# A change to a kernel

A Trainium2 kernel in raw Bass. Each change is traced through the code before it is run; then its result is given, and at the end why.

## The inputs

From the reference program:

~~~python
D_MODEL = 1024
BATCH = 1
SEQ = 512
DEPTH = 2
N_META = 16
BLOCK_Q = 128
N_HEADS_SB = 8
N_HEADS_FOX = 8
HEAD_DIM = D_MODEL // (N_HEADS_SB + N_HEADS_FOX)
D_SB = N_HEADS_SB * HEAD_DIM
D_FOX = N_HEADS_FOX * HEAD_DIM
D_IN_ATTN = 3 * D_SB + 3 * D_FOX + N_HEADS_FOX
D_FF = 2816
POOL_WINDOWS = (2, 4, 8, 16)
N_POOL_GROUPS = len(POOL_WINDOWS)
POOL_GROUP = D_MODEL // N_POOL_GROUPS
RMS_EPS = 1e-6
N_EVEN = (DEPTH + 1) // 2
N_ODD = DEPTH // 2
kernel_name = "hybrid_stickbreak_fox_pool_macaron"
_drawn_inputs = setup_inputs
def setup_inputs(seed: int = 0) -> dict:
    key = jax.random.key(seed)
    ks = jax.random.split(key, 20)
    f32 = jnp.float32
    nrm = lambda k, shp, s: jax.random.normal(k, shp, f32) * s
    return {
        "x": nrm(ks[0], (BATCH, SEQ, D_MODEL), 1.0),
        "meta_tokens": nrm(ks[1], (N_META, D_MODEL), 1.0),
        "g_ffn1": 1.0 + nrm(ks[2], (DEPTH, D_MODEL), 0.02),
        "w_ffn1_in": nrm(ks[3], (DEPTH, D_MODEL, 2 * D_FF), D_MODEL ** -0.5),
        "w_ffn1_out": nrm(ks[4], (DEPTH, D_FF, D_MODEL), D_FF ** -0.5),
        "g_mix": 1.0 + nrm(ks[5], (DEPTH, D_MODEL), 0.02),
        "g_ffn2": 1.0 + nrm(ks[6], (DEPTH, D_MODEL), 0.02),
        "w_ffn2_in": nrm(ks[7], (DEPTH, D_MODEL, 2 * D_FF), D_MODEL ** -0.5),
        "w_ffn2_out": nrm(ks[8], (DEPTH, D_FF, D_MODEL), D_FF ** -0.5),
        "w_attn_in": nrm(ks[9], (N_EVEN, D_MODEL, D_IN_ATTN), D_MODEL ** -0.5),
        "b_forget": 2.0 + nrm(ks[10], (N_EVEN, N_HEADS_FOX), 0.1),
        "w_attn_out": nrm(ks[11], (N_EVEN, D_SB + D_FOX, D_MODEL), (D_SB + D_FOX) ** -0.5),
        "w_pool": nrm(ks[12], (N_ODD, N_POOL_GROUPS, POOL_GROUP, POOL_GROUP), POOL_GROUP ** -0.5),
        "pool_scale": 1.0 + nrm(ks[13], (N_ODD, D_MODEL), 0.02),
        "g_final": 1.0 + nrm(ks[14], (D_MODEL,), 0.02),
    }
def setup_inputs(seed=0):
    import zlib
    import numpy as np
    out = dict(_drawn_inputs(seed))
    spreads = {}
    factors = {'g_ffn1': 4.646,
     'g_mix': 3.177,
     'g_ffn2': 5.957,
     'b_forget': 49.592,
     'pool_scale': 18.685,
     'g_final': 8.22}
    for name, (base, spread) in spreads.items():
        noise = np.random.default_rng([zlib.crc32(name.encode()), seed]).standard_normal(out[name].shape)
        drawn = base * np.exp(spread * noise) if base else spread * noise
        out[name] = __import__('jax').numpy.asarray(drawn.astype(out[name].dtype))
    for name, factor in factors.items():
        out[name] = (out[name] * factor).astype(out[name].dtype)
    return out
~~~

## The kernel

This version passes the check below. Parts that the changes do not touch are left out, as marked.

~~~python
import concourse.bass as bass
from concourse import mybir
from contextlib import ExitStack
import numpy as np
F32 = mybir.dt.float32
F32R = mybir.dt.float32r
ACT = mybir.ActivationFunctionType
ALU = mybir.AluOpType
AXX = mybir.AxisListType.X
P = 128
D = 1024
DK = D // P
META = 16
SEQ = 512
T = META + SEQ
HALF = T // 2
FF = 2816
FT = FF // P
BLOCKS = [8, 8, 6]
HD = 64
NH = 8
SCALE = HD ** -0.5
WINDOWS = (2, 4, 8, 16)
EPS = 1e-6
RING = 4
UNIT = 8 * P
AHEAD = 2
QT = 5
MASKED = -3.0e38
BAND = P + max(WINDOWS) - 1
STEPS = 8
G_FFN1, G_MIX, G_FFN2, G_FINAL, G_POOL = (0, 1), (2, 3), (4, 5), 6, 7
class Phase:
    def __init__(self, kind, n0, t0, x0, s0, xg0, gain, which, layer, last, swapped):
        self.kind, self.n0, self.t0, self.x0, self.s0, self.xg0 = kind, n0, t0, x0, s0, xg0
        self.gain, self.which, self.layer, self.last, self.swapped = gain, which, layer, last, swapped
        self.blocks = []
# ... lines 38 to 62 left out
def trunk(nc, x, meta_tokens, g_ffn1, w_ffn1_in, w_ffn1_out, g_mix, g_ffn2, w_ffn2_in, w_ffn2_out,
          w_attn_in, b_forget, w_attn_out, w_pool, pool_scale, g_final, out):
    PHASES, UNITS = plan()
# ... lines 66 to 68 left out
    with ctx:
        def sb(name, shape, dt=F32, at=ctx):
            return at.enter_context(nc.sbuf_tensor(name, shape, dt))
        def sem(name):
            return ctx.enter_context(nc.semaphore(name))
# ... lines 74 to 119 left out
        stats = sb("stats", [P, 3, 4], F32, late)
        turned_p = [sb(f"turned_p{i}", [P, QT, P], F32, late) for i in range(2)]
        first_probs = sb("first_probs", [P, META], F32, late)
# ... lines 123 to 128 left out
        stick = spare[6]
        probs = [sq, spare[7]]
        fg, fg_abs, fg_sum, fg_neg, fg_one = (t[0:NH, 0:T] for t in (sb_q[0], sb_k[0], sb_q[1], sb_k[1], fx_q[0]))
        c_dram = nc.dram_tensor("c_dram", [2, NH, T], F32).ap()
        B = ((b0_hi, b0_lo), (b1_hi, b1_lo))
        psum = [ctx.enter_context(nc.psum_tensor(f"pair{i}", [P, 2, 512], F32)) for i in range(4)]
# ... lines 135 to 177 left out
        FINAL_X = PHASES[-1].x0
        def xg_base(ph):
            return ph.xg0
# ... lines 181 to 188 left out
        first_masked, first_max, first_exp, first_inv, first_p, first_zero, stick_tail = (sem(n) for n in (
            "first_masked first_max first_exp first_inv first_p first_zero stick_tail").split())
# ... lines 191 to 193 left out
        def halves(ph_last):
            if ph_last:
                return [(0, 0, SEQ, META)]
            return [(0, 0, HALF, 0), (1, 0, HALF, HALF)]
        def pair_of(i, last=False):
            return psum[i][:, 0, :] if last else psum[i][:, :, 0:HALF]
        def tok(ap, last=False):
            return ap[:, META:T] if last else ap.rearrange("p (a b) -> p a b", a=2)
        def stick_tile(g):
            s = g % 4
            k0 = (3 - s) * P
            return k0, max(k0, META), T - max(k0, META)
        def stick_cols(g):
            return stick_tile(g)[2] + (2 * META if g % 4 == 0 else 0)
        def z_psum(g):
            return psum[0][:, g % 2, :]
        def fox_tile(g):
            return META + (g % 4) * P, 2 * META + P - META + (g % 4) * P
        def s_psum(g):
            return psum[1][:, 0, :] if g % 2 == 0 else psum[2][:, :, :].rearrange("p a b -> p (a b)")
        FIRST_S = 384
        FIRST_T = 2 * P
        o_main = psum[3]
        o_first = psum[1][:, 1, 0:2 * META].rearrange("p (a b) -> p a b", a=2)
        def count_ge(eng, sem_, count, apart=False):
            if isinstance(count, int) and count <= 0:
                return
            if apart:
                wait_apart(eng, sem_, count)
            else:
                eng.wait_ge(sem_, count)
        def steps(eng, step, drain):
            for g in range(STEPS):
                step(0, g, True)
            with eng.Fori(1, NH // 2) as hp:
                for g in range(STEPS):
                    step(hp, g, False)
            drain()
        def before(hp, g, lag, first):
            if g >= lag:
                return hp, g - lag
            return None if first else (hp - 1, g - lag + STEPS)
        def v_bank(r):
            bank = r + 3 if r < QT else 6 + (r + 1) % 2
            return psum[bank // 2][:, bank % 2, :]
        def v_turned_out(eng, r, copy):
            kind, jt = r // QT, r % QT
            _, kn = key_tile(jt)
            eng.wait_ge(vt_turned, r + 1)
            if jt == QT - 1:
                eng.wait_ge(v_pad, 1)
            copy(v_tok[0:kn, kind, jt, :], v_bank(r)[0:kn, :]).then_inc(vt_odd if r % 2 else vt_even, 1)
        def key_tile(jt):
            return jt * P, min(P, T - jt * P)
        def stage_heads(sp, ph):
            def stage_qk(hp, e):
                rows = slice(HD * e, HD * (e + 1))
                head = 2 * hp + e
                def put(dst, src):
                    sp.dma_start(dst, src).then_inc(staged[e], 16)
                put(sb_q[e][:, :], qkv[rows, bass.ds(hp, 1), :].rearrange("p a t -> p (a t)"))
                put(sb_k[e][:, 0:T], qkv[rows, bass.ds(hp + 4, 1), :].rearrange("p a t -> p (a t)"))
                put(fx_q[e][0:HD, :], qkv[rows, bass.ds(hp + 12, 1), :].rearrange("p a t -> p (a t)"))
                put(fx_k[e][0:HD, :], qkv[rows, bass.ds(hp + 16, 1), :].rearrange("p a t -> p (a t)"))
                put(fx_q[e][HD + 1:HD + 2, :], c_dram[0, bass.ds(head, 1), :])
                put(fx_k[e][HD:HD + 1, :], c_dram[1, bass.ds(head, 1), :])
            def stage_v(hp, e):
                for kind in range(2):
                    sp.dma_start(head_v[e][:, kind, :, :],
                                 v_tok[:, kind, :, bass.ds((2 * hp + e) * HD, HD)]).then_inc(staged_v[e], 16)
            sp.wait_ge(drained, ph.n0 + 20)
            sp.wait_ge(c_stored, 32)
            sp.wait_ge(aug_ones, 6)
            stage_qk(0, 0)
            stage_qk(0, 1)
            sp.wait_ge(vt_even, QT)
            sp.wait_ge(vt_odd, QT)
            stage_v(0, 0)
            stage_v(0, 1)
            with sp.Fori(1, 4) as hp:
                for e in range(2):
                    sp.wait_ge(fx_pv, STEPS * (hp - 1) + 4 * (e + 1))
                    stage_qk(hp, e)
                    stage_v(hp, e)
        def o_tile(t, hp, kind):
            return t[:, bass.ds(hp + 4 * kind, 1), META:T].rearrange("p a t -> p (a t)")
        def o_firsts(t, hp):
            return t[:, :, :].rearrange("p (a b) t -> p a b t", a=2)[:, :, bass.ds(hp, 1), 0:META].rearrange(
                "p a b t -> p a (b t)")
        def attn_pe(pe, ph, product, sums, X, A):
            def group(i, first=False):
                for j in range(4):
# ... lines 286 to 304 left out
            def turn_v(r):
                kind, jt = r // QT, r % QT
                t0, kn = key_tile(jt)
                if r < 4:
                    pe.wait_ge(drained, ph.n0 + 22 + (r + 1) // 2)
                elif r >= QT:
                    pe.wait_ge(vt_odd if r % 2 else vt_even, (r - 2) // 2 + 1)
                for a in range(4):
                    mm = nc.tensor.transpose(v_bank(r)[0:kn, a * P:(a + 1) * P],
                                             qkv[:, 12 * kind + 8 + a, t0:t0 + kn], ident[:, :])
                mm.then_inc(vt_turned, 1)
            for r in range(QT):
                turn_v(r)
            def scores(hp, g):
                e, s, c = g // 4, g % 4, STEPS * hp + g
                k0, q0, nq = stick_tile(g)
                count_ge(pe, w_done, c - 1)
                if s == 0:
                    pe.wait_ge(staged[e], 96 * hp + 96)
                z = z_psum(g)
                mm = nc.tensor.matmul(z[:, 0:nq], sb_k[e][:, k0:k0 + P], sb_q[e][:, q0:T], start=True, stop=True)
                if s == 0:
                    nc.tensor.matmul(z[:, nq:nq + META], sb_k[e][:, SEQ:SEQ + P], sb_q[e][:, SEQ:T],
                                     start=False, stop=True, skip_group_check=True)
                    mm = nc.tensor.matmul(z[:, nq + META:nq + 2 * META], sb_k[e][:, 0:P], sb_q[e][:, 0:META],
                                          start=False, stop=True, skip_group_check=True)
                mm.then_inc(z_done, 1)
                q0, nk = fox_tile(g)
                count_ge(pe, pt_out, c - 1)
                sc = s_psum(g)
                for c0, c1 in ((0, min(nk, 512)), (512, nk)):
                    if c1 > c0:
                        mm = nc.tensor.matmul(sc[:, c0:c1], fx_q[e][:, q0:q0 + P], fx_k[e][:, c0:c1],
                                              start=True, stop=True)
                if s == 0:
                    mm = nc.tensor.matmul(sc[:, FIRST_S:FIRST_S + META], fx_q[e][:, 0:P], fx_k[e][:, 0:META],
                                          start=True, stop=True)
                mm.then_inc(s_done, 1)
            def turn(hp, g):
                e, s, c = g // 4, g % 4, STEPS * hp + g
                k0, q0, nq = stick_tile(g)
                z = z_psum(g)
                pe.wait_ge(sp_masked, c + 1)
                pe.wait_ge(stick_ready, c + 1)
                nc.tensor.matmul(z[:, 0:stick_cols(g)], neg_tri[:, :], softplus[g % 2][:, 0:stick_cols(g)],
                                 start=False, stop=True, skip_group_check=True)
                if s == 0:
                    later, c0 = softplus[g % 2][:, nq:nq + META], P
                else:
                    later, c0 = stick[:, k0 + P:T], k0 + P - q0
                nc.tensor.matmul(z[:, c0:nq], neg_ones[:, :], later, start=False, stop=True,
                                 skip_group_check=True).then_inc(sticks_done, 1)
                q0, nk = fox_tile(g)
                pe.wait_ge(p_done, c + 1)
                sc = s_psum(g)
                for b in range(s + 2):
                    c1 = min(b * P + P, T)
                    mm = nc.tensor.transpose(sc[0:c1 - b * P, b * P:b * P + P], probs[g % 2][:, b * P:c1], ident[:, :])
                if s == 0:
                    pe.wait_ge(first_p, 2 * hp + e + 1)
                    mm = nc.tensor.transpose(sc[0:META, FIRST_T:FIRST_T + P], first_probs[:, :], ident[:, :])
                mm.then_inc(p_turned, 1)
            def values(hp, g):
                e, s, c = g // 4, g % 4, STEPS * hp + g
                k0, q0, nq = stick_tile(g)
                rows = slice(HD * e, HD * (e + 1))
                w = weight[g % 2]
                if g == 0:
                    count_ge(pe, o_split, 3 * hp)
                if s == 0:
                    pe.wait_ge(staged_v[e], 32 * hp + 32)
                pe.wait_ge(w_masked, c + 1)
                mm = nc.tensor.matmul(o_main[rows, 0, q0 - META:SEQ], head_v[e][:, 0, 3 - s, :], w[:, 0:nq],
                                      start=(s == 0), stop=True, skip_group_check=True)
                if s == 0:
                    nc.tensor.matmul(o_main[rows, 0, SEQ - META:SEQ], head_v[e][:, 0, QT - 1, :], w[:, nq:nq + META],
                                     start=False, stop=True, skip_group_check=True)
                    mm = nc.tensor.matmul(o_first[rows, 0, :], head_v[e][:, 0, 0, :], w[:, nq + META:nq + 2 * META],
                                          start=True, stop=True)
                mm.then_inc(sb_pv, 1)
                pe.wait_ge(pt_out, c + 1)
                q0, nk = fox_tile(g)
                for b in range(s + 2):
                    kb = min(P, nk - b * P)
                    mm = nc.tensor.matmul(o_main[rows, 1, q0 - META:q0 - META + P], head_v[e][0:kb, 1, b, :],
                                          turned_p[g % 2][0:kb, b, :], start=(b == 0), stop=(b == s + 1),
                                          skip_group_check=True)
                if s == 0:
                    mm = nc.tensor.matmul(o_first[rows, 1, :], head_v[e][0:META, 1, 0, :], first_turned[0:META, :],
                                          start=True, stop=True)
                mm.then_inc(fx_pv, 1)
            def pe_step(hp, g, first):
                v, t = before(hp, g, 3, first), before(hp, g, 1, first)
                if v is not None and g != 3:
                    values(*v)
                if first and g == 1:
                    for r in range(QT, 2 * QT):
                        turn_v(r)
                    pe.wait_ge(vt_odd, 1)
                    pe.wait_ge(vt_even, 2)
                scores(hp, g)
                if t is not None:
                    turn(*t)
                if g == 3:
                    if first:
                        pe.wait_ge(vt_even, QT)
                        pe.wait_ge(vt_odd, QT)
                    values(*v)
            def pe_drain():
                last = NH // 2 - 1
                values(last, 5)
                turn(last, 7)
                values(last, 6)
                values(last, 7)
            steps(pe, pe_step, pe_drain)
            n1 = ph.n0 + 24
            pe.wait_ge(o_split, 3 * NH // 2)
            with pe.Fori(0, 2) as i:
                for j in range(4):
                    product(n1 + 4 * i + j, j, DK, X, False)
        def attn_act(act, ph, split, tail, root, X, A):
# ... lines 426 to 436 left out
            act.wait_ge(fg_act, 2)
            nc.scalar.activation(fg_abs, fg_abs, ACT.Ln, bias=1.0).then_inc(fg_act, 1)
            with act.Fori(1, 6) as i:
                for j in range(4):
# ... lines 441 to 443 left out
            def copy(dst, src):
                return nc.scalar.activation(dst, src, ACT.Copy)
            for r in range(1, QT, 2):
                v_turned_out(act, r, copy)
            def act_step(hp, g, first):
                s, c = g % 4, STEPS * hp + g
                if g == 3 and not first:
                    o_upper(hp - 1)
                b = log1p[g % 2][:, 0:stick_cols(g)]
                act.wait_ge(z_done, c + 1)
                count_ge(act, sp_done, c - 1)
                nc.scalar.activation(b, z_psum(g)[:, 0:stick_cols(g)], ACT.Abs).then_inc(abs_done, 1)
                act.wait_ge(abs_done, c + 1)
                nc.scalar.activation(b, b, ACT.Exp, scale=-1.0).then_inc(exp_done, 1)
                q0, nk = fox_tile(g)
                act.wait_ge(max_done, c + 1)
                if s == 0:
                    act.wait_ge(first_max, 2 * hp + g // 4 + 1)
                count_ge(act, p_turned, c - 1)
                nc.scalar.activation(probs[g % 2][:, 0:nk], s_psum(g)[:, 0:nk], ACT.Exp, bias=stats[:, g % 2, 0:1],
                                     accum_out=stats[:, g % 2, 1:2]).then_inc(p_exp, 1)
                act.wait_ge(exp_done, c + 1)
                nc.scalar.activation(b, b, ACT.Ln, bias=1.0).then_inc(ln_done, 1)
                if s == 0:
                    nc.scalar.activation(first_probs[0:META, :], s_psum(g)[0:META, FIRST_S:FIRST_S + META], ACT.Exp,
                                         bias=stats[0:META, 2, 0:1], accum_out=stats[0:META, 2, 1:2]).then_inc(first_exp, 1)
                if first and g == 0:
                    for r in range(QT, 2 * QT, 2):
                        v_turned_out(act, r, copy)
                t = before(hp, g, 1, first)
                if t is not None:
                    stick_weight(*t)
            def stick_weight(hp, g):
                c = STEPS * hp + g
                act.wait_ge(sticks_done, c + 1)
                count_ge(act, sb_pv, c - 1)
                nc.scalar.activation(weight[g % 2][:, 0:stick_cols(g)], z_psum(g)[:, 0:stick_cols(g)],
                                     ACT.Exp).then_inc(w_done, 1)
            def o_upper(hp):
                wait_apart(act, fx_pv, STEPS * hp + STEPS)
                for kind in range(2):
                    nc.scalar.activation(o_tile(X[0], hp, kind), o_main[:, kind, :], ACT.Copy).then_inc(o_hi, 1)
                nc.scalar.activation(o_firsts(X[0], hp), o_first, ACT.Copy).then_inc(o_hi, 1)
            def act_drain():
                stick_weight(NH // 2 - 1, 7)
                o_upper(NH // 2 - 1)
# ... lines 490 to 499 left out
        def attn_dve(dve, ph, split, tail, inverse, X, A):
            dve.wait_ge(wf_split, 1)
            nc.vector.tensor_tensor(wf_lo[:, :, :], wf_raw[:, :, :], wf_hi[:, :, :], ALU.subtract).then_inc(wf_split, 1)
            def group(i, first=False):
                for j in range(4):
# ... lines 505 to 517 left out
                    if first and j == 0:
                        dve.wait_ge(fg_step, 1)
                        nc.vector.tensor_scalar(fg, fg, bf_col[:, 0:1], None, ALU.add).then_inc(fg_step, 1)
                        nc.vector.memset(fg_one, 1.0).then_inc(fg_step, 1)
            group(0, True)
# ... lines 523 to 525 left out
            dve.wait_ge(fg_step, 4)
            nc.vector.tensor_tensor_scan(fg_sum, fg_one, fg, 0.0, ALU.mult, ALU.add).then_inc(fg_step, 1)
            dve.wait_ge(fg_step, 5)
            nc.vector.tensor_scalar(fg_neg, fg_sum, -1.0, None, ALU.mult).then_inc(fg_step, 1)
            with dve.Fori(1, 6) as i:
                group(i)
            for r in range(0, QT, 2):
                v_turned_out(dve, r, nc.vector.tensor_copy)
            def dve_step(hp, g, first):
# ... lines 535 to 538 left out
                sc = s_psum(g)
                dve.wait_ge(s_done, c + 1)
                diag = sc[:, q0:q0 + P]
                nc.vector.tensor_tensor(diag, diag, causal[:, :], ALU.add).then_inc(s_masked, 1)
                if s == 0:
                    diag = sc[0:META, FIRST_S:FIRST_S + META]
                    nc.vector.tensor_tensor(diag, diag, causal[0:META, 0:META], ALU.add).then_inc(first_masked, 1)
                dve.wait_ge(s_masked, c + 1)
                nc.vector.tensor_reduce(stats[:, g % 2, 0:1], sc[:, 0:nk], AXX, ALU.max, negate=True).then_inc(max_done, 1)
                if s == 0:
                    dve.wait_ge(first_masked, 2 * hp + e + 1)
                    nc.vector.tensor_reduce(stats[0:META, 2, 0:1], diag, AXX, ALU.max, negate=True).then_inc(first_max, 1)
                dve.wait_ge(p_exp, c + 1)
                nc.vector.reciprocal(stats[:, g % 2, 2:3], stats[:, g % 2, 1:2]).then_inc(p_inv, 1)
                w = stick_cols(g)
                dve.wait_ge(ln_done, c + 1)
                nc.vector.scalar_tensor_tensor(softplus[g % 2][:, 0:w], z_psum(g)[:, 0:w], 0.0, log1p[g % 2][:, 0:w],
                                               ALU.max, ALU.add).then_inc(sp_done, 1)
                dve.wait_ge(p_inv, c + 1)
                p = probs[g % 2][:, 0:nk]
                nc.vector.tensor_scalar(p, p, stats[:, g % 2, 2:3], None, ALU.mult).then_inc(p_done, 1)
                if s == 0:
                    dve.wait_ge(first_exp, 2 * hp + e + 1)
                    nc.vector.reciprocal(stats[0:META, 2, 2:3], stats[0:META, 2, 1:2]).then_inc(first_inv, 1)
                    dve.wait_ge(first_inv, 2 * hp + e + 1)
                    nc.vector.tensor_scalar(first_probs[0:META, :], first_probs[0:META, :], stats[0:META, 2, 2:3], None,
                                            ALU.mult).then_inc(first_p, 1)
                t = before(hp, g, 1, first)
                if t is not None:
                    fox_turned(*t)
                if first and g == 0:
                    for r in range(QT + 1, 2 * QT, 2):
                        v_turned_out(dve, r, nc.vector.tensor_copy)
                    dve.wait_ge(vt_turned, 2 * QT)
                count_ge(dve, sticks_done, c)
                if s == 0:
                    nc.vector.memset(stick, 0.0).then_inc(stick_ready, 1)
                else:
                    _, q1, nq = stick_tile(g - 1)
                    dve.wait_ge(sp_masked, c)
                    if s == 1:
                        nc.vector.tensor_tensor(stick[:, SEQ:T], stick[:, SEQ:T], softplus[(g - 1) % 2][:, nq:nq + META],
                                                ALU.add).then_inc(stick_tail, 1)
                        dve.wait_ge(stick_tail, 2 * hp + e + 1)
                    nc.vector.tensor_tensor(stick[:, q1:T], stick[:, q1:T], softplus[(g - 1) % 2][:, 0:nq],
                                            ALU.add).then_inc(stick_ready, 1)
            def fox_turned(hp, g):
                s, c = g % 4, STEPS * hp + g
                dve.wait_ge(p_turned, c + 1)
                count_ge(dve, fx_pv, c - 1)
                src = s_psum(g)
                if s == 0:
                    nc.vector.tensor_copy(first_turned[0:META, :], src[0:META, FIRST_T:FIRST_T + META])
                if s == 3:
                    nc.vector.tensor_copy(turned_p[g % 2][0:META, 4, :], src[0:META, 4 * P:5 * P])
                full = min(s + 2, 4)
                nc.vector.tensor_copy(turned_p[g % 2][:, 0:full, :],
                                      src[:, 0:full * P].rearrange("p (b q) -> p b q", q=P)).then_inc(pt_out, 1)
            def o_lower(hp):
                for kind in range(2):
                    dve.wait_ge(o_hi, 3 * hp + kind + 1)
                    nc.vector.tensor_tensor(o_tile(X[1], hp, kind), o_main[:, kind, :], o_tile(X[0], hp, kind),
                                            ALU.subtract).then_inc(o_split, 1)
                dve.wait_ge(o_hi, 3 * hp + 3)
                nc.vector.tensor_tensor(o_firsts(X[1], hp), o_first, o_firsts(X[0], hp), ALU.subtract).then_inc(o_split, 1)
            def dve_drain():
                fox_turned(NH // 2 - 1, 7)
                o_lower(NH // 2 - 1)
# ... lines 607 to 609 left out
            with dve.Fori(0, 2) as i:
                for j in range(4):
# ... lines 612 to 616 left out
                    hm = tok(h[:, m, :])
                    nc.vector.tensor_tensor(hm, pair_of(j), hm, ALU.add).then_inc(drained, 1)
                    if j < 3:
                        split(n + AHEAD + 1, (j + AHEAD + 1) % RING)
                    dve.wait_ge(drained, n + 1)
                    tail(m, ph.x0 + m, ph.xg0 + m, A, ph.gain, 0)
        def wait_apart(eng, sem_, count):
            if not isinstance(count, int):
                count = eng.to_reg(count)
            eng.wait_ge(consts, 8)
            eng.wait_ge(sem_, count)
        def splits_of(first, j):
            return [[3, 4], [4], [], []][j] if first else [AHEAD]
        def z_pair(a):
            return (a + 1) % 4
        @block.sync
        def _(sp):
            def fetch_x(c):
                cols = slice(c * 2 * P, (c + 1) * 2 * P)
                sp.dma_start(x_in[:, :, cols], x[0, :, cols].rearrange("(a p) d -> p a d", p=P)).then_inc(x_landed[c], 16)
            fetch_x(0)
            sp.dma_start(meta_in[:, :], meta_tokens).then_inc(meta_landed, 16)
            def strip(w, r0, nk, c0, width=P):
                return w[r0:r0 + nk * P, bass.ds(c0, width)].rearrange("(k p) c -> p k c", p=P)
            def dst(j, nk, width=P):
                return raw[j][:, 0:nk * width].rearrange("p (k c) -> p k c", c=width)
            def fetch_to(n, j, nk, src, width=P):
                if not isinstance(n, int) or n >= RING:
                    sp.wait_ge(lo_ready, n - RING + 1)
                sp.dma_start(dst(j, nk, width), src).then_inc(landed[j], 16)
            for ph in PHASES:
                if ph.kind == "ffn":
                    wi, wo = w_in[ph.which][ph.layer], w_out[ph.which][ph.layer]
                    for n0, t0, f0, nf in ph.blocks:
                        def in_group(i):
                            for j in range(4):
                                if isinstance(i, int) and n0 == 0 and j == 3:
                                    for c in range(1, 4):
                                        fetch_x(c)
                                c = (f0 + 2 * i + j // 2) * P + (j % 2) * FF
                                fetch_to(n0 + 4 * i + j, j, DK, strip(wi, 0, DK, c))
# ... lines 658 to 664 left out
                elif ph.kind == "attn":
                    sp.dma_start(wf_raw[:, :, :], w_attn_in[0, :, 6 * SEQ:6 * SEQ + NH].rearrange("(k p) c -> p k c", p=P))\
                      .then_inc(fg_landed, 16)
                    sp.dma_start(bf_col[:, :], b_forget.rearrange("l h -> h l")).then_inc(fg_landed, 16)
                    with sp.Fori(0, 6) as i:
                        for j in range(4):
# ... lines 671 to 679 left out
            for t in range(SEQ // P):
                for half, done in ((0, y_first), (1, y_second)):
                    cols = slice(half * 512, (half + 1) * 512)
                    sp.wait_ge(done, t + 1)
                    sp.dma_start(out[0, t * P:(t + 1) * P, cols], y_out[:, t, cols]).then_inc(y_stored, 16)
            sp.wait_ge(y_stored, 32 * (SEQ // P))
        def land_wait(eng, n, j):
            eng.wait_ge(landed[j], (n - j) * (16 // RING) + 16)
        @block.scalar
        def _(act):
# ... lines 690 to 694 left out
            def split(n, j):
                if isinstance(n, int) and n >= UNITS:
                    return
                land_wait(act, n, j)
                if not isinstance(n, int) or n >= RING:
                    act.wait_ge(unit_done, n - RING + 1)
                nc.scalar.activation(w_hi[j][:, :], raw[j][:, :], ACT.Copy).then_inc(hi_ready, 1)
            def tail(m, x1, X, gain, lo):
                v = h[:, m, lo:T]
                if gain is not None:
                    nc.scalar.activation(X[0][:, m, lo:T], v, ACT.Copy,
                                         scale=gains[:, gain * DK + m:gain * DK + m + 1] if isinstance(m, int)
                                         else gains[:, bass.ds(m + gain * DK, 1)]).then_inc(xg_hi_ready, 1)
                elif lo:
                    nc.scalar.activation(y_gained[:, m * SEQ:(m + 1) * SEQ], v, ACT.Copy,
                                         scale=gains[:, G_FINAL * DK + m:G_FINAL * DK + m + 1]).then_inc(scaled, 1)
                wait_apart(act, sq_added, x1)
                nc.scalar.activation(sq[:, lo:T], v, ACT.Square).then_inc(sq_ready, 1)
            def root(s, last):
                act.wait_ge(sums_done, s + 1)
                lo = META if last else 0
                nc.scalar.activation(tok(sq[:, :], last), pair_of(3, last), ACT.Sqrt, scale=1.0 / D,
                                     bias=eps_col[:, 0:1]).then_inc(root_ready, 1)
            act.wait_ge(consts, 8)
            nc.scalar.preload_act_table_set("sqrt_and_others")
# ... lines 720 to 728 left out
            for ph in PHASES:
                X, A = B[ph.swapped], B[not ph.swapped]
# ... lines 731 to 755 left out
                        def out_group(i):
                            for j in range(4):
                                n = n1 + 4 * i + j
                                ahead = AHEAD + final
                                split(n + ahead, (j + ahead) % RING)
                                if final:
                                    wait_apart(act, drained, n + 1)
                                    tail(4 * i + j, ph.x0 + 4 * i + j, X, ph.gain, lo)
# ... lines 764 to 771 left out
                else:
# ... lines 773 to 775 left out
                    nc.scalar.activation(root_col[0:META, 4:5], psum[0][0:META, 0, 4:5], ACT.Sqrt, scale=1.0 / D,
                                         bias=eps_col[0:META, 0:1]).then_inc(root_ready, 1)
                    act.wait_ge(rinv_ready, ph.s0 + 1)
                    for a in range(QT):
# ... lines 780 to 797 left out
            nc.scalar.activation(root_col[:, 0:4], psum[3][:, 1, 0:4], ACT.Sqrt, scale=1.0 / D,
                                 bias=eps_col[:, 0:1]).then_inc(root_ready, 1)
            act.wait_ge(rinv_ready, len(PHASES) + 1)
            for t in range(SEQ // P):
# ... lines 802 to 804 left out
        def _(dve):
            def split(n, j):
                if isinstance(n, int) and n >= UNITS:
                    return
                dve.wait_ge(hi_ready, n + 1)
                nc.vector.tensor_tensor(w_lo[j][:, :], raw[j][:, :], w_hi[j][:, :], ALU.subtract).then_inc(lo_ready, 1)
            def tail_gained(m, xg1, X, gain, lo):
                if gain is not None:
                    dve.wait_ge(xg_hi_ready, xg1 + 1)
                    g = gains[:, gain * DK + m:gain * DK + m + 1] if isinstance(m, int) else gains[:, bass.ds(m + gain * DK, 1)]
                    nc.vector.scalar_tensor_tensor(X[1][:, m, lo:T], h[:, m, lo:T], g, X[0][:, m, lo:T],
                                                   ALU.mult, ALU.subtract).then_inc(xg_ready, 1)
            def tail_sum(x1, lo):
                dve.wait_ge(sq_ready, x1 + 1)
                dve.wait_ge(sq_added, x1)
                nc.vector.tensor_tensor(sumsq[:, lo:T], sumsq[:, lo:T], sq[:, lo:T], ALU.add).then_inc(sq_added, 1)
            def tail(m, x1, xg1, X, gain, lo):
                tail_gained(m, xg1, X, gain, lo)
                tail_sum(x1, lo)
            def inverse(s, last):
                dve.wait_ge(root_ready, s + 1)
                lo = META if last else 0
                nc.vector.reciprocal(rinv[:, lo:T], sq[:, lo:T]).then_inc(rinv_ready, 1)
                nc.vector.memset(sumsq[:, :], 0.0).then_inc(zeroed, 1)
                dve.wait_ge(rinv_ready, s + 1)
                dve.wait_ge(zeroed, s + 2)
# ... lines 831 to 837 left out
            def evacuate_x(m):
                dve.wait_ge(turned, m + 1)
                nc.vector.tensor_copy(h[:, m, META:T], psum[3][:, m % 2, :]).then_inc(x_drained, 1)
# ... lines 841 to 857 left out
            for ph in PHASES:
                X, A = B[ph.swapped], B[not ph.swapped]
# ... lines 860 to 917 left out
                else:
# ... lines 919 to 935 left out
                    def add_pooled(m):
                        dve.wait_ge(pool_done, m + 1)
                        nc.vector.scalar_tensor_tensor(
                            h[:, m, META:T], psum[m // 2][:, m % 2, :], gains[:, G_POOL * DK + m:G_POOL * DK + m + 1],
                            h[:, m, META:T], ALU.mult, ALU.add).then_inc(drained if m % 2 else pool_added, 1)
                    for m in range(6):
                        add_pooled(m)
# ... lines 943 to 950 left out
            dve.wait_ge(root_ready, len(PHASES) + 1)
            nc.vector.reciprocal(rinv_col[:, 0:4], root_col[:, 0:4]).then_inc(rinv_ready, 1)
            dve.wait_ge(rinv_ready, len(PHASES) + 1)
            for t in range(SEQ // P):
# ... lines 955 to 958 left out
        def _(pe):
            def product(n, j, nk, rhs, last, ready=None, ready0=0):
                pe.wait_ge(lo_ready, n + 1)
                if not isinstance(n, int) or n >= RING:
# ... lines 963 to 974 left out
            def turn_y(m, tiles, bank):
                pe.wait_ge(scaled, m + 1)
                for a in tiles:
                    mm = nc.tensor.transpose(psum[a][:, bank, (m % 4) * P:(m % 4 + 1) * P],
                                             y_gained[:, m * SEQ + a * P:m * SEQ + (a + 1) * P], ident[:, :])
                    if m % 4 == 3:
                        mm.then_inc(y_turned, 1)
            def pool_pe(ph, X):
                n0 = ph.n0
                def by_token(a, g):
                    t, kn = key_tile(a)
                    for k in range(2):
                        for v, w in ((0, w_hi), (0, w_lo), (1, w_hi)):
                            mm = nc.tensor.matmul(
                                psum[z_pair(a)][0:kn, g // 2, g % 2 * 2 * P:(g % 2 + 1) * 2 * P],
                                X[v][:, 2 * g + k, t:t + kn], w[g][:, k * 2 * P:(k + 1) * 2 * P],
                                start=(k == 0 and v == 0 and w is w_hi), stop=(k == 1 and v == 1))
                    return mm
# ... lines 993 to 1039 left out
            def sums(s, x1, n, last):
                pe.wait_ge(sq_added, x1)
                if n > 0:
                    pe.wait_ge(drained, n)
                for bank, c0, cols, t0 in halves(last):
                    mm = nc.tensor.matmul(psum[3][:, bank, c0:c0 + cols], ones[:, :], sumsq[:, t0:t0 + cols],
                                          start=True, stop=True)
                mm.then_inc(sums_done, 1)
            pe.wait_ge(consts, 8)
            pe.wait_ge(consts2, 1)
            def turn_x(m):
                if m % 2 == 0:
                    pe.wait_ge(x_landed[m // 2], 16)
                if m >= 2:
                    pe.wait_ge(x_drained, m - 1)
                for a in range(SEQ // P):
                    mm = nc.tensor.transpose(psum[3][:, m % 2, a * P:(a + 1) * P], x_in[:, a, m * P:(m + 1) * P], ident[:, :])
                mm.then_inc(turned, 1)
# ... lines 1058 to 1092 left out
            for ph in PHASES:
                X, A = B[ph.swapped], B[not ph.swapped]
                if ph.kind == "ffn":
                    for b, (n0, t0, f0, nf) in enumerate(ph.blocks):
                        def in_group(i, first=False):
                            if first:
                                first_three(ph, X)
                                pe.wait_ge(root_ready, ph.s0 + 1)
                            for j in range(3 if first else 0, 4):
                                product(n0 + 4 * i + j, j, DK, X, ph.last)
# ... lines 1103 to 1131 left out
        def _(pool):
            for t in (ident, neg_tri, causal):
                nc.gpsimd.memset(t[:, :], {id(ident): 0.0, id(neg_tri): -1.0, id(causal): 0.0}[id(t)]).then_inc(consts, 1)
            nc.gpsimd.memset(ones[:, :], 1.0).then_inc(consts, 1)
            nc.gpsimd.memset(neg_ones[:, :], -1.0).then_inc(consts, 1)
            nc.gpsimd.memset(eps_col[:, :], EPS).then_inc(consts, 1)
            nc.gpsimd.memset(qkv_scale[:, :], 1.0).then_inc(consts, 1)
            pool.wait_ge(consts, 7)
            nc.gpsimd.memset(qkv_scale[:, 0:4:3], SCALE).then_inc(consts, 1)
            nc.gpsimd.affine_select(out=ident[:, :], in_=ident[:, :], compare_op=ALU.not_equal, fill=1.0, base=0,
                                    pattern=[[-1, P]], channel_multiplier=1).then_inc(consts2, 1)
# ... lines 1143 to 1146 left out
            for ph in PHASES:
                if ph.kind != "attn":
                    continue
                pool.wait_ge(drained, ph.n0 + 1)
                nc.gpsimd.memset(v_tok[:, :, QT - 1, :], 0.0).then_inc(v_pad, 1)
                pool.wait_ge(fg_step, 6)
                pool.dma_start(c_dram[0], fg_sum).then_inc(c_stored, 16)
                pool.dma_start(c_dram[1], fg_neg).then_inc(c_stored, 16)
                pool.wait_ge(v_pad, 1)
                for e in range(2):
                    nc.gpsimd.memset(fx_q[e][HD:HD + 2, :], 1.0).then_inc(aug_ones, 1)
                    nc.gpsimd.memset(fx_k[e][HD:HD + 2, :], 1.0).then_inc(aug_ones, 1)
                pool.wait_ge(aug_ones, 4)
                for e in range(2):
                    nc.gpsimd.memset(sb_k[e][:, T:SEQ + P], 0.0).then_inc(aug_ones, 1)
                nc.gpsimd.memset(first_probs[:, :], 0.0).then_inc(first_zero, 1)
                def mask(t, g, done):
                    _, q0, nq = stick_tile(g)
                    if g % 4 == 0:
                        both = t[:, nq:nq + 2 * META].rearrange("p (a b) -> p a b", a=2)
                        nc.gpsimd.affine_select(out=both, in_=both, compare_op=ALU.is_gt, fill=0.0, base=0,
                                                pattern=[[0, 2], [1, META]], channel_multiplier=-1)
                    ahead = META if g % 4 == 3 else 0
                    own = t[:, 0:P - ahead]
                    nc.gpsimd.affine_select(out=own, in_=own, compare_op=ALU.is_gt, fill=0.0, base=ahead,
                                            pattern=[[1, P - ahead]], channel_multiplier=-1).then_inc(done, 1)
                def weight_mask(hp, g):
                    wait_apart(pool, w_done, STEPS * hp + g + 1)
                    mask(weight[g % 2], g, w_masked)
                def pool_step_(hp, g, first):
                    wait_apart(pool, sp_done, STEPS * hp + g + 1)
                    mask(softplus[g % 2], g, sp_masked)
                    t = before(hp, g, 1, first)
                    if t is not None:
                        weight_mask(*t)
                steps(pool, pool_step_, lambda: weight_mask(NH // 2 - 1, 7))
                pool.wait_ge(drained, ph.n0 + 24 + DK + 1)
                for i, w in enumerate(WINDOWS):
                    b = band[:, i, :]
                    nc.gpsimd.memset(b, 1.0 / w).then_inc(bands, 1)
                    pool.wait_ge(bands, 4 * i + 1)
                    nc.gpsimd.affine_select(out=b, in_=b, compare_op=ALU.is_ge, fill=0.0, base=0,
                                            pattern=[[1, BAND]], channel_multiplier=-1).then_inc(bands, 1)
                    pool.wait_ge(bands, 4 * i + 2)
                    nc.gpsimd.affine_select(out=b, in_=b, compare_op=ALU.is_ge, fill=0.0, base=w - 1,
                                            pattern=[[-1, BAND]], channel_multiplier=1).then_inc(bands, 1)
                    pool.wait_ge(bands, 4 * i + 3)
                    nc.gpsimd.affine_select(out=b, in_=b, compare_op=ALU.not_equal, fill=1.0 / w - 1.0, base=0,
                                            pattern=[[-1, BAND]], channel_multiplier=1).then_inc(bands, 1)
_INS = ["x", "meta_tokens", "g_ffn1", "w_ffn1_in", "w_ffn1_out", "g_mix", "g_ffn2", "w_ffn2_in", "w_ffn2_out",
        "w_attn_in", "b_forget", "w_attn_out", "w_pool", "pool_scale", "g_final"]
def kernel(**inputs):
# ... lines 1199 to 1202 left out
    for name in _INS:
        a = np.ascontiguousarray(inputs[name])
        arrays[f"in_{name}"] = a
        args.append(nc.dram_tensor(f"in_{name}", a.shape, mybir.dt.from_np(a.dtype), kind="ExternalInput").ap())
    out = nc.dram_tensor("out_y", (1, SEQ, D), F32, kind="ExternalOutput").ap()
# ... lines 1208 to 1211 left out
~~~

## The check

Each version is built for the chip and then run in the instruction-level simulator with its race detector on. The run must end, and the outputs must be finite and agree with the reference within bounds. A version can fail by a data race, a semaphore race, a deadlock, NaN or inf, wrong values, a read of memory that it has not written, or a refusal by the build. The simulator fills memory that was never written with NaN and refuses most reads of bytes that still belong to an earlier tile.

## Change 1, to the kernel above

~~~diff
--- before.py
+++ after.py
@@ -272,8 +272,9 @@
             stage_v(0, 1)
             with sp.Fori(1, 4) as hp:
                 for e in range(2):
+                    sp.wait_ge(s_done, STEPS * (hp - 1) + 4 * (e + 1))
+                    stage_qk(hp, e)
                     sp.wait_ge(fx_pv, STEPS * (hp - 1) + 4 * (e + 1))
-                    stage_qk(hp, e)
                     stage_v(hp, e)
         def o_tile(t, hp, kind):
             return t[:, bass.ds(hp + 4 * kind, 1), META:T].rearrange("p a t -> p (a t)")
@@ -340,12 +341,13 @@
                     mm = nc.tensor.matmul(sc[:, FIRST_S:FIRST_S + META], fx_q[e][:, 0:P], fx_k[e][:, 0:META],
                                           start=True, stop=True)
                 mm.then_inc(s_done, 1)
-            def turn(hp, g):
+            def sticks(hp, g):
                 e, s, c = g // 4, g % 4, STEPS * hp + g
                 k0, q0, nq = stick_tile(g)
                 z = z_psum(g)
                 pe.wait_ge(sp_masked, c + 1)
-                pe.wait_ge(stick_ready, c + 1)
+                if s > 0:
+                    pe.wait_ge(stick_ready, c + 1)
                 nc.tensor.matmul(z[:, 0:stick_cols(g)], neg_tri[:, :], softplus[g % 2][:, 0:stick_cols(g)],
                                  start=False, stop=True, skip_group_check=True)
                 if s == 0:
@@ -354,8 +356,12 @@
                     later, c0 = stick[:, k0 + P:T], k0 + P - q0
                 nc.tensor.matmul(z[:, c0:nq], neg_ones[:, :], later, start=False, stop=True,
                                  skip_group_check=True).then_inc(sticks_done, 1)
+            def turn(hp, g):
+                e, s, c = g // 4, g % 4, STEPS * hp + g
                 q0, nk = fox_tile(g)
                 pe.wait_ge(p_done, c + 1)
+                if s == 0:
+                    pe.wait_ge(first_exp, 2 * hp + e + 1)
                 sc = s_psum(g)
                 for b in range(s + 2):
                     c1 = min(b * P + P, T)
@@ -395,8 +401,6 @@
                 mm.then_inc(fx_pv, 1)
             def pe_step(hp, g, first):
                 v, t = before(hp, g, 3, first), before(hp, g, 1, first)
-                if v is not None and g != 3:
-                    values(*v)
                 if first and g == 1:
                     for r in range(QT, 2 * QT):
                         turn_v(r)
@@ -404,7 +408,10 @@
                     pe.wait_ge(vt_even, 2)
                 scores(hp, g)
                 if t is not None:
+                    sticks(*t)
                     turn(*t)
+                if v is not None and g != 3:
+                    values(*v)
                 if g == 3:
                     if first:
                         pe.wait_ge(vt_even, QT)
@@ -413,6 +420,7 @@
             def pe_drain():
                 last = NH // 2 - 1
                 values(last, 5)
+                sticks(last, 7)
                 turn(last, 7)
                 values(last, 6)
                 values(last, 7)
@@ -455,6 +463,11 @@
                 nc.scalar.activation(b, z_psum(g)[:, 0:stick_cols(g)], ACT.Abs).then_inc(abs_done, 1)
                 act.wait_ge(abs_done, c + 1)
                 nc.scalar.activation(b, b, ACT.Exp, scale=-1.0).then_inc(exp_done, 1)
+                act.wait_ge(exp_done, c + 1)
+                nc.scalar.activation(b, b, ACT.Ln, bias=1.0).then_inc(ln_done, 1)
+                t = before(hp, g, 1, first)
+                if t is not None:
+                    stick_weight(*t)
                 q0, nk = fox_tile(g)
                 act.wait_ge(max_done, c + 1)
                 if s == 0:
@@ -462,17 +475,12 @@
                 count_ge(act, p_turned, c - 1)
                 nc.scalar.activation(probs[g % 2][:, 0:nk], s_psum(g)[:, 0:nk], ACT.Exp, bias=stats[:, g % 2, 0:1],
                                      accum_out=stats[:, g % 2, 1:2]).then_inc(p_exp, 1)
-                act.wait_ge(exp_done, c + 1)
-                nc.scalar.activation(b, b, ACT.Ln, bias=1.0).then_inc(ln_done, 1)
                 if s == 0:
                     nc.scalar.activation(first_probs[0:META, :], s_psum(g)[0:META, FIRST_S:FIRST_S + META], ACT.Exp,
                                          bias=stats[0:META, 2, 0:1], accum_out=stats[0:META, 2, 1:2]).then_inc(first_exp, 1)
                 if first and g == 0:
                     for r in range(QT, 2 * QT, 2):
                         v_turned_out(act, r, copy)
-                t = before(hp, g, 1, first)
-                if t is not None:
-                    stick_weight(*t)
             def stick_weight(hp, g):
                 c = STEPS * hp + g
                 act.wait_ge(sticks_done, c + 1)
@@ -548,40 +556,38 @@
                 if s == 0:
                     dve.wait_ge(first_masked, 2 * hp + e + 1)
                     nc.vector.tensor_reduce(stats[0:META, 2, 0:1], diag, AXX, ALU.max, negate=True).then_inc(first_max, 1)
-                dve.wait_ge(p_exp, c + 1)
-                nc.vector.reciprocal(stats[:, g % 2, 2:3], stats[:, g % 2, 1:2]).then_inc(p_inv, 1)
                 w = stick_cols(g)
                 dve.wait_ge(ln_done, c + 1)
                 nc.vector.scalar_tensor_tensor(softplus[g % 2][:, 0:w], z_psum(g)[:, 0:w], 0.0, log1p[g % 2][:, 0:w],
                                                ALU.max, ALU.add).then_inc(sp_done, 1)
-                dve.wait_ge(p_inv, c + 1)
-                p = probs[g % 2][:, 0:nk]
-                nc.vector.tensor_scalar(p, p, stats[:, g % 2, 2:3], None, ALU.mult).then_inc(p_done, 1)
-                if s == 0:
-                    dve.wait_ge(first_exp, 2 * hp + e + 1)
-                    nc.vector.reciprocal(stats[0:META, 2, 2:3], stats[0:META, 2, 1:2]).then_inc(first_inv, 1)
-                    dve.wait_ge(first_inv, 2 * hp + e + 1)
-                    nc.vector.tensor_scalar(first_probs[0:META, :], first_probs[0:META, :], stats[0:META, 2, 2:3], None,
-                                            ALU.mult).then_inc(first_p, 1)
-                t = before(hp, g, 1, first)
-                if t is not None:
-                    fox_turned(*t)
-                if first and g == 0:
-                    for r in range(QT + 1, 2 * QT, 2):
-                        v_turned_out(dve, r, nc.vector.tensor_copy)
-                    dve.wait_ge(vt_turned, 2 * QT)
-                count_ge(dve, sticks_done, c)
-                if s == 0:
-                    nc.vector.memset(stick, 0.0).then_inc(stick_ready, 1)
-                else:
+                if s > 0:
                     _, q1, nq = stick_tile(g - 1)
+                    count_ge(dve, sticks_done, c)
                     dve.wait_ge(sp_masked, c)
+                    dve.wait_ge(stick_ready, c)
                     if s == 1:
                         nc.vector.tensor_tensor(stick[:, SEQ:T], stick[:, SEQ:T], softplus[(g - 1) % 2][:, nq:nq + META],
                                                 ALU.add).then_inc(stick_tail, 1)
                         dve.wait_ge(stick_tail, 2 * hp + e + 1)
                     nc.vector.tensor_tensor(stick[:, q1:T], stick[:, q1:T], softplus[(g - 1) % 2][:, 0:nq],
                                             ALU.add).then_inc(stick_ready, 1)
+                t = before(hp, g, 1, first)
+                if t is not None:
+                    fox_turned(*t)
+                dve.wait_ge(p_exp, c + 1)
+                nc.vector.reciprocal(stats[:, g % 2, 2:3], stats[:, g % 2, 1:2]).then_inc(p_inv, 1)
+                dve.wait_ge(p_inv, c + 1)
+                p = probs[g % 2][:, 0:nk]
+                nc.vector.tensor_scalar(p, p, stats[:, g % 2, 2:3], None, ALU.mult).then_inc(p_done, 1)
+                if s == 0:
+                    dve.wait_ge(first_exp, 2 * hp + e + 1)
+                    nc.vector.reciprocal(stats[0:META, 2, 2:3], stats[0:META, 2, 1:2]).then_inc(first_inv, 1)
+                    dve.wait_ge(first_inv, 2 * hp + e + 1)
+                    nc.vector.tensor_scalar(first_probs[0:META, :], first_probs[0:META, :], stats[0:META, 2, 2:3], None,
+                                            ALU.mult).then_inc(first_p, 1)
+                if first and g == 0:
+                    for r in range(QT + 1, 2 * QT, 2):
+                        v_turned_out(dve, r, nc.vector.tensor_copy)
             def fox_turned(hp, g):
                 s, c = g % 4, STEPS * hp + g
                 dve.wait_ge(p_turned, c + 1)
@@ -1179,6 +1185,12 @@
                     t = before(hp, g, 1, first)
                     if t is not None:
                         weight_mask(*t)
+                    if g % 4 == 0:
+                        if first and g == 0:
+                            pool.wait_ge(vt_turned, 2 * QT)
+                        else:
+                            wait_apart(pool, sticks_done, STEPS * hp + g)
+                        nc.gpsimd.memset(stick, 0.0).then_inc(stick_ready, 1)
                 steps(pool, pool_step_, lambda: weight_mask(NH // 2 - 1, 7))
                 pool.wait_ge(drained, ph.n0 + 24 + DK + 1)
                 for i, w in enumerate(WINDOWS):
~~~

### Trace

1. The diff, hunk by hunk.
- `stage_heads`: `stage_qk(hp, e)` now waits on `s_done`, `stage_v` still on `fx_pv`. Buffers `sb_q`, `sb_k`, `fx_q`, `fx_k`; semaphore `staged`.
- PE `turn` splits into `sticks` and `turn`. The `stick_ready` wait is kept only for s > 0; a `first_exp` wait is added at s == 0.
- `pe_step` becomes scores, sticks, turn, values. `pe_drain` gains `sticks(last, 7)`.
- ACT: `Ln` and `stick_weight` move ahead of the `probs` Exp.
- DVE: softplus, stick update, `fox_turned`, then the normalisation. The stick memset, the s == 0 `sticks_done` wait and the `vt_turned` wait leave; a `stick_ready >= c` wait arrives.
- Pool: memsets `stick` at g = 0 and 4, incrementing `stick_ready`.

2. Staging. Can `stage_qk(1, 0)` overwrite operands still being read? `s_done` reaches 4 on the last score matmul of `scores(0,3)`. The z matmuls reading `sb_q[0]` and `sb_k[0]` precede it, and the Trainium skill (TensorE: Matmul & The Clock Gate) says matmuls complete in program order. `sticks`, `turn` and `values` never read these four buffers. For e = 1 the count is 8. For hp = 3 the counts are 20 and 24. Can a later batch help meet `staged[e] >= 96*hp + 96`? The next batch needs the `s_done` of tiles that follow that wait, so no. `head_v` keeps its `fx_pv` guard. Closed.

3. `stick_ready` now has two incrementers. By hand: c=0 Pool gives 1. c=1 DVE waits for 1, gives 2. c=2 waits for 2, gives 3; c=3 waits for 3, gives 4. At c=4 Pool waits `sticks_done >= 4`; `sticks(0,3)` had waited `stick_ready >= 4`. Pool gives 5, and DVE at c=5 waits for 5. At hp=1, g=0 Pool waits for 8, gives 9. At the last s == 0 tile, c=28, it waits for 28 and gives 29. Each increment is ordered after its predecessor, and each PE wait precedes the next Pool increment through `sticks_done`. No semaphore race.

4. Data of `stick`. Does the memset collide with a PE read or DVE write? `sticks(0,3)` is the last reader before c=4, and `sticks_done >= 4` covers it and the DVE write behind it. At s == 0 `later` is `softplus[...]`, so dropping PE's wait exposes nothing. DVE's read of the Pool zeros at c=5 is behind `stick_ready >= 5`. At c=0 `stick` is `spare[6]`, whose definition is left out. The removed DVE guard `vt_turned >= 2 * QT` reappears verbatim on Pool before the memset, behind PE's reads and what PE waited for.

5. The removed s == 0 wait on `sticks_done` also guarded softplus reuse. Can DVE at c=5 write `softplus[1]` while `sticks(0,3)` reads it? DVE waits `ln_done >= 6`. ACT issues that Ln after `stick_weight(0,3)` in its step 4, which waited `sticks_done >= 4`. That orders it. At c=1 there is no earlier stick reader; at c=9 the same chain gives `sticks_done >= 8`. For even c the preceding odd step has s > 0 and still waits. The removed `vt_turned` wait could also matter for `softplus[1]` at c=1, but `ln_done >= 2` follows ACT's copy of r=9, which waited `vt_turned >= 10`. Closed.

6. First trips for deadlock.
- PE step 0: scores. ACT step 0: Abs, Exp, Ln, probs, first exp, V copies 5, 7, 9. DVE step 0: masks, maxima, softplus, normalisation, copies 6, 8. None needs Pool's memset.
- PE step 1: `turn_v(5..9)` needs, of those copies, 5, 6 and 7, then `scores(0,1)`. Pool masks softplus before waiting `vt_turned >= 10`, so `sticks(0,0)` gets `sp_masked >= 1`. `turn(0,0)` needs DVE step 0 and ACT step 0's `first_exp` only.
- DVE step 1 waits `sticks_done >= 1`, `stick_ready >= 1`, `p_turned >= 1`; all arrive. ACT's `stick_weight(0,0)` needs only `sticks_done >= 1`, then the probs Exp gives `p_exp` 2.

7. Moving values behind turn: can ACT wait on values while turn waits on ACT? Middle step c: `stick_weight` of c-1 needs `sb_pv >= c - 2`, values of c-3, in PE step c after the turn of c-1. That turn needs `p_done >= c`, from DVE step c-1, fed by `p_exp` of ACT step c-1, already finished. DVE step c-1 runs `fox_turned` of c-2 first; it needs `p_turned >= c - 1` and `fx_pv >= c - 3`, both from PE step c-1. PE scores at c need `w_done >= c - 1` and `pt_out >= c - 1`, both from step c-1. At c=3: `sb_pv >= 1` comes from `values(0,0)` after `turn(0,2)`, whose `p_done` 3 is from step 2. No cycle.

8. Head change. ACT `o_upper(hp-1)` at g=3 needs `fx_pv >= 8*hp`, now the last work of PE step 2, behind `turn(hp,1)`, which depends on DVE step 1. `values(hp,0)` stays at the end of step 3 and waits `o_split >= 3*hp`. The `o_lower(hp-1)` call site is in omitted lines. Its `o_hi` waits are met by ACT's step 3 beginning. SP reaches `stage_qk(hp,1)` after `fx_pv >= 8*(hp-1)+4`, well before `scores(hp,4)`.

9. Drain. Values 29, sticks 31, turn 31, values 30, values 31. ACT's last weight needs `sb_pv >= 30`, given by values 29. DVE's last `fox_turned` needs `fx_pv >= 30`, the same. Pool needs `w_done >= 32`. All met.

10. PSUM. `z_psum` uses banks 0/1. ACT weight of c-1 and DVE softplus of c are in different banks; the Trainium skill (PSUM — Partial Sum Buffer) makes two engines in one bank and quadrant an error. Sticks of c-1 follow `sp_masked`, hence softplus and Abs. `s_psum` uses bank 2 or 4-5. Turn at s == 0 could overwrite bank 2 while ACT reads `FIRST_S`; the added `first_exp` wait closes that. `fox_turned` of c-1 and ACT's probs Exp at c use different banks. Values use banks 3, 6, 7, and `start` flags are unchanged.

11. Scratch reuse. `log1p`: the Abs still waits `sp_done >= c - 1`, and the moved Ln keeps `exp_done`. `probs`: `p_turned >= c - 1` remains. `weight`: `sb_pv`. `turned_p`: `fx_pv`. `stats` column 0 at c is written after DVE's own `p_exp` wait for c-2; column 1 is protected because `p_turned` follows `p_done`. The s == 0 normalisation keeps `first_exp` and `first_inv`.

12. Operands. The Pool memset targets SBUF, and `wait_apart` with a register count is already used by Pool. It adds two such waits in the loop body; how registers are released is not visible, a small residual risk.

13. Weighing. No fault was found. The riskiest new access is Pool's memset of `stick` against PE and DVE, closed by `wait_apart(pool, sticks_done, STEPS * hp + g)` and DVE's `stick_ready >= c`. Second is softplus reuse after s == 0, closed through `ln_done`. The forecast is a pass, with residual doubt on the omitted aliasing and register use.

Verdict before the run: it passes the check (chance of passing: 86 in 100).

### Result

The version passed the check.

## Why change 1 passed

A near version failed with a data race:

~~~text
PsumBankConflict: PSUM bank conflict (core 0): PE WRITE(pair1) and the earlier Activation READ(pair1) both use PSUM bank 2, partitions 0-31, and nothing orders them: the earlier instruction is Activation instruction #212 and engine PE is only synchronized with Activation instructions through #211.
Prior Instruction I-2290 : ACT Activation out=[dt.float32@first_probs_set:[[16, 16], [1, 16]], dt.float32@stats_set+9:[[12, 16], [1, 1]]] in=[dt.float32@pair1_set+384:[[1024, 16], [1, 16]], dt.float32@stats_set+8:[[12, 16], [1, 1]], 1, 0] func=ActivationFunctionType.Exp  update:S[first_exp]++1
[cut]
~~~

From that version to this one:

~~~diff
--- before.py
+++ after.py
@@ -361,4 +361,6 @@
                 q0, nk = fox_tile(g)
                 pe.wait_ge(p_done, c + 1)
+                if s == 0:
+                    pe.wait_ge(first_exp, 2 * hp + e + 1)
                 sc = s_psum(g)
                 for b in range(s + 2):
~~~

The version holds most narrowly in PSUM bank 2 at s == 0. `first_probs` is made by an ACT Exp that reads `s_psum(g)[0:META, FIRST_S:FIRST_S + META]`, issued after the main `probs` Exp. PE's `turn` then transposes into columns 0 to 383 of the same bank. The bytes differ, since FIRST_S is 384, but the bank and quadrant are the same.

`pe.wait_ge(p_done, c + 1)` covers only the main Exp: DVE increments `p_done` before its own `first_exp` wait. In the earlier kernel, PE's `stick_ready` wait at s == 0 also covered the second Exp, because DVE issued that increment after waiting for `first_exp`. The change drops that wait at s == 0 and moves the memset to Pool. The added `pe.wait_ge(first_exp, 2 * hp + e + 1)` restores the order.

The near version differs only by lacking those two lines. Its message names Activation #212, the Exp reading `pair1_set+384` with `update:S[first_exp]++1`, against a PE write to bank 2, and says PE is synchronized only through #211, which is likely the main Exp.

The deciding rule is one bank and quadrant, two engines, no order. It comes from the message, and the Trainium skill (PSUM — Partial Sum Buffer) states the same hazard.

The trace in hindsight. The forecast was right. Step 10 decided it: it names the `FIRST_S` read and closes it with the `first_exp` wait. Step 4 goes too far where it says that dropping PE's wait exposes nothing: that holds for the data of `stick`, but the dropped wait also ordered the second Exp's read of bank 2, which only the new `first_exp` wait of step 10 covers. No other false step was found. Step 13 ranks the Pool memset and softplus reuse as riskiest, while the near version's run shows the break at the point step 10 closed. Step 4 rests on the unseen definition behind `spare[6]`, step 8 on the unseen call of `o_lower`, and step 12 on unseen register handling. The pass settles for the checker the doubts about aliasing and the two added Pool register waits. It settles nothing about them on a chip.

To carry over. When a wait is removed or its increment moves to another engine, list what it also ordered in passing, here a second ACT read of a PSUM bank that PE then writes. Compare by bank and quadrant, not by column.
